# A change to a kernel

A Trainium2 kernel in Tile for eight cores. Each change is traced through the code before it is run; then its result is given, and at the end why.

## The inputs

From the reference program:

~~~python
D_MODEL = 1024
BATCH = 1
SEQ = 1024
DEPTH = 1
CHUNK = 64
SUB = 16
N_SUB = CHUNK // SUB
EPS = 1e-6
A_HEADS = 8
A_DK = 128
A_KEY = A_HEADS * A_DK
A_DV = D_MODEL // A_HEADS
B_HEADS = 4
B_KEY = D_MODEL // 2
B_DK = B_KEY // B_HEADS
B_DV = D_MODEL // B_HEADS
B_RANK = 16
B_GATE_NORM = 16.0
C_HEADS = 8
C_DK = 128
C_KEY = C_HEADS * C_DK
C_DV = D_MODEL // C_HEADS
C_CONV = 4
C_QKV = 2 * C_KEY + D_MODEL
D_FF = 4 * D_MODEL
N_BRANCH = 3
SPLITS = (A_KEY, A_KEY, D_MODEL, D_MODEL,
          B_KEY, B_KEY, D_MODEL, B_RANK, D_MODEL,
          C_QKV, C_HEADS, C_HEADS, D_MODEL,
          N_BRANCH * D_MODEL)
N_IN = 2 * A_KEY + 2 * D_MODEL + 2 * B_KEY + 2 * D_MODEL + B_RANK + C_QKV + 2 * C_HEADS + D_MODEL + N_BRANCH * D_MODEL
kernel_name = 'hybrid_hgrn2_gla_gdn_encoder'
_first_inputs = setup_float32
_narrow_inputs = setup_float32
~~~

The reference program's inputs, by name, type and shape, before any split over the cores:

~~~text
x: bfloat16 [1, 1024, 1024]
ln_mix_pre: bfloat16 [1, 1024]
ln_mix_post: bfloat16 [1, 1024]
ln_mlp_pre: bfloat16 [1, 1024]
ln_mlp_post: bfloat16 [1, 1024]
w_in: bfloat16 [1, 1024, 14368]
hgrn_lb_logits: bfloat16 [1, 1024]
gla_w_gk: bfloat16 [1, 16, 512]
gla_b_gk: bfloat16 [1, 512]
gdn_conv: bfloat16 [1, 4, 3072]
gdn_a_log: bfloat16 [1, 8]
gdn_dt_bias: bfloat16 [1, 8]
hgrn_onorm: bfloat16 [1, 128]
gla_onorm: bfloat16 [1, 256]
gdn_onorm: bfloat16 [1, 128]
w_out: bfloat16 [1, 1024, 1024]
w_up: bfloat16 [1, 1024, 4096]
w_down: bfloat16 [1, 4096, 1024]
~~~

## The kernel

This version passes the check below.

~~~python
from contextlib import ExitStack
import ml_dtypes
import numpy as np
import concourse.bass as bass
import concourse.tile as tile
from concourse import mybir
from concourse.kernels.custom_comms.mesh import (
    tile_mesh_allgather_device,
    tile_mesh_alltoall_device,
)
BF = mybir.dt.bfloat16
F32 = mybir.dt.float32
AF = mybir.ActivationFunctionType
OP = mybir.AluOpType
GROUPS = [list(range(8))]
T = 1024
D = 1024
EPS = 1e-6
NG = 8
C = 128
C_AQ, C_AF, C_AI, C_AG = 0, 1024, 2048, 3072
C_BQ, C_BK, C_BV, C_BGK, C_BG = 4096, 4608, 5120, 6144, 6160
C_CQ, C_CK, C_CV, C_CA, C_CG, C_M = 7184, 8208, 9232, 10256, 10272, 11296
def input_shard_spec():
    eight = ("core_a", "core_b", "hbm")
    return {
        "gla_w_gk": (None, None, ("core_a", "core_b")),
        "gla_b_gk": (None, ("core_a", "core_b")),
        "gdn_a_log": (None, eight),
        "gdn_dt_bias": (None, eight),
    }
def _constants():
    i = np.arange(128)
    j_, i_ = np.meshgrid(i, i, indexing="ij")
    low = j_ < i_
    def lev(s):
        return low & (j_ // (2 * s) == i_ // (2 * s)) & (j_ // s != i_ // s)
    gla = [low & (j_ // 16 != i_ // 16), lev(8), lev(4), lev(2), lev(1), j_ == i_]
    gla = np.stack(gla, 1).reshape(128, -1)
    gdn = np.stack([lev(1 << k).T for k in range(7)], 1).reshape(128, -1)
    ident = np.eye(128)
    upper = (j_ <= i_) * 1.0
    ones = np.ones((128, 128))
    cb = np.concatenate([ident, gdn, upper, ones], 1)
    cf = np.concatenate([upper, ones], 1)
    sel = np.zeros((8, 16))
    for r in range(8):
        sel[r, r] = 1
        sel[r, 8] = r % 2
        sel[r, 9] = 1 - r % 2
    return (
        cb.astype(ml_dtypes.bfloat16),
        cf.astype(np.float32),
        sel.astype(np.float32),
        gla.astype(np.uint8),
    )
def kernel(tc: tile.TileContext, ins: dict, outs: list) -> None:
    nc = tc.nc
    V, A, P, PE = nc.vector, nc.scalar, nc.gpsimd, nc.tensor
    out = outs[0]
    ins = {n: v[:] for n, v in ins.items()}
    X_AX = mybir.AxisListType.X
    x2d = ins["x"][0]
    w_in = ins["w_in"][0]
    def mm(o, lhsT, rhs, start=True, stop=True, **kw):
        return PE.matmul(o, lhsT, rhs, start=start, stop=stop, **kw)
    def flat(a):
        return a.rearrange("p g c -> p (g c)")
    def bc(a, n):
        return a.unsqueeze(2).to_broadcast([128, a.shape[1], n])
    with ExitStack() as es:
        const = es.enter_context(tc.tile_pool(name="const", bufs=1))
        keep = es.enter_context(tc.tile_pool(name="keep", bufs=1))
        np_cb, np_cf, np_sel, np_gm = _constants()
        d_cb = nc.inline_tensor(np_cb, name="cb")
        d_cf = nc.inline_tensor(np_cf, name="cf")
        d_sel = nc.inline_tensor(np_sel, name="sel")
        d_gm = nc.inline_tensor(np_gm, name="gm")
        pid = nc.sync.partition_id()
        pid_a = A.partition_id()
        es.enter_context(tc.block(schedule_with_timeline_sim=True))
        A.preload_act_table_set("natural_log_exp_and_others")
        cb = const.tile([128, np_cb.shape[1]], BF, name="cbt")
        cf = const.tile([128, np_cf.shape[1]], F32, name="cft")
        gm = const.tile([128, 6, 128], mybir.dt.uint8, name="gm")
        sel = const.tile([128, 16], F32, name="selt")
        ident = cb[:, 0:128]
        gdnm = cb[:, 128 : 128 + 896].rearrange("p (l c) -> p l c", l=7)
        upb = cb[:, 1024:1152]
        oneb = cb[:, 1152:1280]
        upf = cf[:, 0:128]
        onef = cf[:, 128:256]
        par = const.tile([128, 32], F32, name="par")
        alog = const.tile([128, 2], BF, name="alog")
        mhalf = const.tile([128, 16], F32, name="mhalf")
        P.memset(mhalf[:], -0.5)
        eps4 = const.tile([128, 1], F32, name="eps4")
        P.memset(eps4[:], EPS * 4)
        yG = keep.tile([128, 8, 128], BF, name="yG")
        yGB = keep.tile([128, 8, 256], BF, name="yGB")
        def rsqrt(o, ss, scale, n, f=1.0):
            V.tensor_scalar(out=o, in0=ss, scalar1=scale / f ** 2, scalar2=EPS / f ** 2, op0=OP.mult, op1=OP.add)
            return P.tensor_tensor(out=o, in0=o, in1=mhalf[:, 0:n], op=OP.pow)
        rg = es.enter_context(tc.tile_pool(name="rg", bufs=2, reuse_waits="tile"))
        gx = es.enter_context(tc.tile_pool(name="gx", bufs=1, reuse_waits="tile"))
        es1 = ExitStack()
        ph = es1.enter_context(tc.tile_pool(name="ph1", bufs=1))
        rot = es1.enter_context(tc.tile_pool(name="rot", bufs=2))
        espj = ExitStack()
        pj = espj.enter_context(tc.psum_pool(name="pj", bufs=2, side="right"))
        iv = es1.enter_context(tc.psum_pool(name="iv", bufs=3))
        sc = es1.enter_context(tc.psum_pool(name="sc", bufs=1))
        gl = es1.enter_context(tc.psum_pool(name="gl", bufs=2))
        wp = es.enter_context(tc.tile_pool(name="wp", bufs=1, side="right", reuse_waits="tile"))
        esx = ExitStack()
        px = esx.enter_context(tc.tile_pool(name="px", bufs=1))
        rx = esx.enter_context(tc.tile_pool(name="rx", bufs=4))
        def ps_pj():
            return pj.tile([128, 512], F32, name="pj")
        def ps_sc():
            return sc.tile([128, 512], F32, name="sc")
        def ps_iv():
            return iv.tile([128, 512], F32, name="iv")
        def ps_gl():
            return gl.tile([128, 512], F32, name="gl")
        def ps_ivb():
            return iv.tile([128, 1024], BF, name="iv")
        W = {}
        def wcols(c0, n, dyn):
            a = w_in[:, bass.ds(pid * 128 + c0, n)] if dyn == 1 else (
                w_in[:, bass.ds((pid // 2) * n + c0, n)] if dyn == 2 else w_in[:, c0 : c0 + n])
            return a.rearrange("(k p) c -> p k c", p=128)
        def loadw(name, cols, tag=None):
            w = wp.tile([128, 8, sum(n for _, n, _ in cols)], BF, name=f"w_{tag or name}")
            o = 0
            for c0, n, dyn in cols:
                nc.sync.dma_start(out=w[:, :, o : o + n], in_=wcols(c0, n, dyn))
                o += n
            W[name] = w
        xts = [px.tile([128, 2, D], BF, name=f"xt{i}") for i in range(4)]
        def loadx(i):
            nc.sync.dma_start(out=xts[i][:], in_=x2d[i * 256 : (i + 1) * 256, :].rearrange("(a p) d -> p a d", p=128))
        loadx(0)
        lnr = px.tile([8, 128], BF, name="lnr")
        nc.scalar.dma_start(out=lnr[:], in_=ins["ln_mix_pre"][0].rearrange("(r c) -> r c", c=128))
        nc.scalar.dma_start(out=cb[:, 0:128], in_=d_cb[:, 0:128])
        nc.scalar.dma_start(out=sel[:], in_=d_sel[bass.ds(pid_a, 1), :].to_broadcast([128, 16]))
        loadx(1)
        loadw("ck", [(C_CK, 128, 1)])
        loadx(2)
        loadx(3)
        loadw("tok", [(C_AI, 128, 1), (C_CA, 16, 0)])
        prow = ph.tile([32, 128], BF, name="prow")
        P.memset(prow[:], 0.0)
        for r0, n, src in (
            (0, 8, ins["ln_mlp_pre"][0].rearrange("(r c) -> r c", c=128)),
            (8, 1, ins["gla_b_gk"]),
        ):
            nc.sync.dma_start(out=prow[r0 : r0 + n, :], in_=src)
        conv = ins["gdn_conv"][0]
        for t in range(3):
            nc.sync.dma_start(
                out=prow[12 + 4 * t : 16 + 4 * t, :],
                in_=conv[:, bass.ds(pid * 128 + t * 1024, 128)],
            )
        wgk = ph.tile([16, 128], BF, name="wgk")
        nc.sync.dma_start(out=wgk[:], in_=ins["gla_w_gk"][0])
        nc.sync.dma_start(out=alog[:, 0:1], in_=ins["gdn_a_log"].to_broadcast([128, 1]))
        nc.sync.dma_start(out=alog[:, 1:2], in_=ins["gdn_dt_bias"].to_broadcast([128, 1]))
        nc.sync.dma_start(out=cf[:], in_=d_cf[:, :])
        loadw("cv", [(C_CV, 128, 1)])
        loadw("cq", [(C_CQ, 128, 1)])
        nc.sync.dma_start(out=cb[:, 128:], in_=d_cb[:, 128:])
        loadw("tokb", [(C_BV, 256, 2), (C_BGK, 16, 0)])
        loadw("bk", [(C_BK, 128, 2)])
        loadw("bq", [(C_BQ, 128, 2)])
        nc.sync.dma_start(out=gm[:].rearrange("p l c -> p (l c)"), in_=d_gm[:, :])
        loadw("af", [(C_AF, 128, 1)], "ck")
        loadw("aq", [(C_AQ, 128, 1)], "cv")
        loadw("gb", [(C_BG, 256, 2), (C_M + 1024, 256, 2)])
        loadw("g", [(C_AG, 128, 1), (C_CG, 128, 1), (C_M, 128, 1), (C_M + 2048, 128, 1)])
        onw = const.tile([128, 512], BF, name="onw")
        for o, c, n in ((0, 128, "hgrn_onorm"), (128, 128, "gdn_onorm"), (256, 256, "gla_onorm")):
            nc.sync.dma_start(out=onw[:, o : o + c], in_=ins[n].to_broadcast([128, c]))
        hT = wp.tile([128, 8, T], BF, name="hT")
        lnT = px.tile([128, 8], F32, name="lnT")
        pln = ps_ivb()
        PE.transpose(pln[:, 0:8], lnr[:, :], cb[0:8, 0:8])
        V.tensor_copy(out=lnT[:], in_=pln[:, 0:8])
        for i in range(8):
            xi = xts[i // 2][:, i % 2, :]
            ss = rx.tile([128, 1], F32, name="ss")
            junk = px.tile([128, D], BF, name="junk")
            A.activation(out=junk[:], in_=xi, func=AF.Square, accum_out=ss[:])
            lnv = rx.tile([128, 1], F32, name="lnv")
            A.activation(out=lnv[:], in_=ss[:], func=AF.Ln, scale=1.0 / D, bias=EPS)
            rs = rx.tile([128, 1], F32, name="rs")
            A.activation(out=rs[:], in_=lnv[:], func=AF.Exp, scale=-0.5)
            dx = rx.tile([128, 128], BF, name="dx")
            V.tensor_scalar(out=dx[:], in0=ident, scalar1=rs[:], scalar2=None, op0=OP.mult)
            for u in range(2):
                pt = ps_iv() if u == 0 else ps_gl()
                for d in range(4):
                    dd = u * 4 + d
                    mm(pt[:, d * 128 : (d + 1) * 128], xi[:, dd * 128 : (dd + 1) * 128], dx[:])
                n = 4 - u
                V.tensor_tensor(
                    out=hT[:, u * 4 : u * 4 + n, i * 128 : (i + 1) * 128],
                    in0=pt[:, 0 : n * 128].rearrange("p (d t) -> p d t", d=n),
                    in1=bc(lnT[:, u * 4 : u * 4 + n], 128), op=OP.mult)
                for d in range(n, 4):
                    dd = u * 4 + d
                    A.activation(out=hT[:, dd, i * 128 : (i + 1) * 128], in_=pt[:, d * 128 : (d + 1) * 128], func=AF.Copy, scale=lnT[:, dd : dd + 1])
        hTo = wp.tile([128, 8, 512], BF, name="hTo")
        A.dma_start(out=hTo[:], in_=hT[:, :, bass.ds((pid_a % 2) * 512, 512)])
        esx.close()
        gd = es1.enter_context(tc.tile_pool(name="gd", bufs=1, reuse_waits="tile"))
        pst = ps_ivb()
        PE.transpose(pst[:, 0:32], prow[:, :], cb[0:32, 0:32])
        V.tensor_copy(out=par[:], in_=pst[:, 0:32])
        dg = ph.tile([128, 12, 128], BF, name="dg")
        for j in range(12):
            V.tensor_scalar(out=dg[:, j, :], in0=ident, scalar1=par[:, 12 + j : 13 + j], scalar2=None, op0=OP.mult)
        def proj(w, half):
            p = ps_pj()
            for k in range(8):
                mm(p[:], w[:, k, :], hT[:, k, half * 512 : (half + 1) * 512], start=(k == 0), stop=(k == 7))
            return p
        def hs(h):
            return slice(h * 512, (h + 1) * 512)
        vtok = ph.tile([128, NG, 128], BF, name="vtok")
        cab = ph.tile([128, NG, 16], F32, name="cab")
        for g0, n in ((0, 3), (3, 3), (6, 2)):
            p = ps_pj()
            for g in range(g0, g0 + n):
                o = (g - g0) * 144
                for k in range(8):
                    mm(p[:, o : o + 144], hT[:, k, g * 128 : (g + 1) * 128], W["tok"][:, k, :], start=(k == 0), stop=(k == 7))
            pv = p[:, 0 : n * 144].rearrange("p (g c) -> p g c", c=144)
            V.tensor_copy(out=cab[:, g0 : g0 + n, :], in_=pv[:, :, 128:144])
            A.copy(out=vtok[:, g0 : g0 + n, :], in_=pv[:, :, 0:128])
        own = sel[:, 0:8].unsqueeze(1).to_broadcast([128, NG, 8])
        ca = ph.tile([128, NG], F32, name="ca")
        cbt = ph.tile([128, NG], F32, name="cbeta")
        for dst, o in ((ca, 0), (cbt, 8)):
            scr8 = rot.tile([128, NG, 8], F32, name="scr8")
            V.tensor_tensor(out=scr8[:], in0=cab[:, :, o : o + 8], in1=own, op=OP.mult)
            V.reduce_sum(out=dst[:], in_=scr8[:], axis=X_AX)
        early = []
        def act_e(**kw):
            early.append(A.activation(**kw))
        beta = ph.tile([128, NG], F32, name="beta")
        act_e(out=beta[:], in_=cbt[:], func=AF.Exp, scale=-1.0)
        V.tensor_scalar(out=beta[:], in0=beta[:], scalar1=1.0, scalar2=None, op0=OP.add)
        V.reciprocal(out=beta[:], in_=beta[:])
        la = ph.tile([128, NG], F32, name="la")
        l1 = ph.tile([128, NG], F32, name="l1")
        l2 = ph.tile([128, NG], F32, name="l2")
        ea = ph.tile([128, 1], F32, name="ea")
        A.activation(out=l1[:], in_=ca[:], func=AF.Abs, bias=alog[:, 1:2])
        V.tensor_scalar(out=l2[:], in0=ca[:], scalar1=alog[:, 1:2], scalar2=0.0, op0=OP.add, op1=OP.max)
        act_e(out=l1[:], in_=l1[:], func=AF.Exp, scale=-1.0)
        act_e(out=l1[:], in_=l1[:], func=AF.Ln, bias=1.0)
        act_e(out=ea[:], in_=alog[:, 0:1], func=AF.Exp)
        V.tensor_tensor(out=l2[:], in0=l2[:], in1=l1[:], op=OP.add)
        V.tensor_scalar(out=la[:], in0=l2[:], scalar1=ea[:], scalar2=-1.0, op0=OP.mult, op1=OP.mult)
        pb = ps_iv()
        mm(pb[:, 0:8], upf, la[:])
        mm(pb[:, 8:16], onef, la[:], skip_group_check=True)
        bt = ph.tile([128, 16], F32, name="bt")
        V.tensor_copy(out=bt[:], in_=pb[:, 0:16])
        nbt = ph.tile([128, NG], F32, name="nbt")
        V.tensor_scalar(out=nbt[:], in0=bt[:, 0:8], scalar1=-1.0, scalar2=None, op0=OP.mult)
        eb = ph.tile([128, NG], F32, name="eb")
        act_e(out=eb[:], in_=bt[:, 0:8], func=AF.Exp)
        al = ph.tile([128, NG], F32, name="al")
        act_e(out=al[:], in_=bt[:, 8:16], func=AF.Exp)
        ek = ph.tile([128, NG], F32, name="ek")
        V.tensor_tensor(out=ek[:], in0=bt[:, 8:16], in1=bt[:, 0:8], op=OP.subtract)
        act_e(out=ek[:], in_=ek[:], func=AF.Exp)
        beb = ph.tile([128, NG], F32, name="beb")
        V.tensor_tensor(out=beb[:], in0=beta[:], in1=eb[:], op=OP.mult)
        nbeta = ph.tile([128, NG], F32, name="nbeta")
        V.tensor_scalar(out=nbeta[:], in0=beta[:], scalar1=-1.0, scalar2=None, op0=OP.mult)
        ebr = gx.tile([128, NG, 128], BF, name="ebr")
        DmB = gd.tile([128, NG, 128], BF, name="DmB")
        DTB = gd.tile([128, NG, 128], BF, name="DTB")
        for hh in range(2):
            h4 = slice(hh * 4, hh * 4 + 4)
            up8 = rg.tile([128, 4, 128], F32, name="Lo")
            for g4 in range(4):
                g = hh * 4 + g4
                V.tensor_scalar(out=up8[:, g4, :], in0=upf, scalar1=la[:, g : g + 1], scalar2=None, op0=OP.mult)
            pbr = ps_iv() if hh == 0 else ps_gl()
            mm(pbr[:], onef, flat(up8[:]))
            DT = rg.tile([128, 4, 128], F32, name="P1")
            Dm = rg.tile([128, 4, 128], F32, name="Zi")
            act_e(out=flat(ebr[:, h4, :]), in_=pbr[:], func=AF.Exp)
            for g4 in range(4):
                g = hh * 4 + g4
                V.tensor_scalar(out=DT[:, g4, :], in0=pbr[:, g4 * 128 : (g4 + 1) * 128], scalar1=nbt[:, g : g + 1], scalar2=0.0, op0=OP.add, op1=OP.min)
                V.tensor_scalar(out=Dm[:, g4, :], in0=pbr[:, g4 * 128 : (g4 + 1) * 128], scalar1=nbt[:, g : g + 1], scalar2=0.0, op0=OP.add, op1=OP.max)
            act_e(out=DTB[:, h4, :], in_=DT[:], func=AF.Exp)
            act_e(out=DmB[:, h4, :], in_=Dm[:], func=AF.Exp, scale=-1.0)
        P.tensor_tensor(out=DTB[:], in0=DTB[:], in1=upb.unsqueeze(1).to_broadcast([128, NG, 128]), op=OP.mult)
        nosync = mybir.DependencyInfo(mybir.DependencyClass.NoSync, mybir.DependencyReason.DATA)
        users = list(early)
        current = [None]
        def act_set(name):
            sw = A.preload_act_table_set(name)
            for u in users:
                tc.add_manual_dep(sw.ins, u.ins.name, nosync, reason="table set")
            users.clear()
            users.append(sw)
            current[0] = sw
        def act_s(**kw):
            i = A.activation(**kw)
            tc.add_manual_dep(i.ins, current[0].ins.name, nosync, reason="table set")
            users.append(i)
            return i
        act_set("silu_and_others")
        raw = {}
        def craw(n):
            t = (gx if n == "cv" else gd).tile([128, T + 4], BF, name=f"raw_{n}")
            P.memset(t[:, 0:4], 0.0)
            for h in range(2):
                p = proj(W[n], h)
                A.copy(out=t[:, 4 + h * 512 : 516 + h * 512], in_=p[:])
            raw[n] = t
        ktok = gd.tile([128, NG, 128], BF, name="ktok")
        vc = gx.tile([128, NG, 128], BF, name="vc")
        qc = gd.tile([128, T], BF, name="qc")
        def conv_tok(n, ti, dst):
            craw(n)
            for hh in range(2):
                p = ps_iv() if n == "ck" else ps_sc()
                for g4 in range(4):
                    for j in range(4):
                        o = 1 + j + (hh * 4 + g4) * 128
                        mm(p[:, g4 * 128 : (g4 + 1) * 128], raw[n][:, o : o + 128], dg[:, ti * 4 + j, :], start=(j == 0), stop=(j == 3))
                act_s(out=flat(dst[:, hh * 4 : hh * 4 + 4, :]), in_=p[:], func=AF.Silu)
        conv_tok("ck", 1, ktok)
        ssk = ph.tile([128, 16], F32, name="ssk")
        rk = ph.tile([128, 16], F32, name="rk")
        for hh in range(2):
            h4 = slice(hh * 4, hh * 4 + 4)
            sq = rot.tile([128, 4, 128], BF, name="Kd")
            V.tensor_tensor(out=sq[:], in0=ktok[:, h4, :], in1=ktok[:, h4, :], op=OP.mult)
            V.reduce_sum(out=ssk[:, h4], in_=sq[:], axis=X_AX)
        i_rk = rsqrt(rk[:, 0:8], ssk[:, 0:8], 1.0, 8)
        ktn = gx.tile([128, NG, 128], BF, name="ktn")
        kn = ph.tile([128, T], BF, name="o_C")
        qkT = gd.tile([128, NG, 256], BF, name="qkT")
        rhs = gd.tile([128, NG, 256], BF, name="rhs")
        LN = gd.tile([128, NG, 128], BF, name="LN")
        V.tensor_tensor(out=ktn[:], in0=ktok[:], in1=bc(rk[:, 0:8], 128), op=OP.mult)
        ptk = ps_ivb()
        for g in range(NG):
            PE.transpose(ptk[:, g * 128 : (g + 1) * 128], ktn[:, g, :], ident)
        A.copy(out=kn[:], in_=ptk[:])
        for hh in range(2):
            h4 = slice(hh * 4, hh * 4 + 4)
            pk = ps_iv()
            for g4 in range(4):
                cc = slice((hh * 4 + g4) * 128, (hh * 4 + g4 + 1) * 128)
                mm(pk[:, g4 * 128 : (g4 + 1) * 128], kn[:, cc], kn[:, cc])
            for g4 in range(4):
                g = hh * 4 + g4
                i_LN = V.scalar_tensor_tensor(out=LN[:, g, :], in0=pk[:, g4 * 128 : (g4 + 1) * 128], scalar=nbeta[:, g : g + 1], in1=DmB[:, g, :], op0=OP.mult, op1=OP.mult)
        Xi = Zi = None
        for li in range(7):
            Lo = rg.tile([128, NG, 128], BF, name="Lo")
            P1 = rg.tile([128, NG, 128], BF, name="P1")
            last = li == 6
            Zn = rg.tile([128, NG, 128], BF, name="Zi") if li else None
            Xn = None if last else rg.tile([128, NG, 128], BF, name="Xi")
            for hh in range(2):
                h4 = slice(hh * 4, hh * 4 + 4)
                idb = ident.unsqueeze(1).to_broadcast([128, 4, 128])
                V.tensor_tensor(out=Lo[:, h4, :], in0=LN[:, h4, :], in1=gdnm[:, li : li + 1, :].to_broadcast([128, 4, 128]), op=OP.mult)
                pp = ps_iv()
                for g4 in range(4):
                    g = hh * 4 + g4
                    mm(pp[:, g4 * 128 : (g4 + 1) * 128], Lo[:, g, :], ident if li == 0 else Zi[:, g, :])
                V.tensor_tensor(out=P1[:, h4, :], in0=pp[:].rearrange("p (g c) -> p g c", g=4), in1=idb, op=OP.add)
                if li == 0:
                    V.tensor_tensor(out=Xn[:, h4, :], in0=Lo[:, h4, :], in1=idb, op=OP.add)
                    continue
                pz = ps_iv()
                for g4 in range(4):
                    g = hh * 4 + g4
                    mm(pz[:, g4 * 128 : (g4 + 1) * 128], Xi[:, g, :], P1[:, g, :])
                A.copy(out=flat(Zn[:, h4, :]), in_=pz[:])
                if not last:
                    pxx = ps_iv()
                    for g4 in range(4):
                        g = hh * 4 + g4
                        mm(pxx[:, g4 * 128 : (g4 + 1) * 128], P1[:, g, :], Xi[:, g, :])
                    A.copy(out=flat(Xn[:, h4, :]), in_=pxx[:])
            Xi, Zi = Xn, (P1 if li == 0 else Zn)
        conv_tok("cv", 2, vc)
        gkr = rot.tile([16, 512], BF, name="kdt")
        p = ps_pj()
        for k in range(8):
            mm(p[0:16, :], W["tokb"][:, k, 256:272], hTo[:, k, :], start=(k == 0), stop=(k == 7))
        V.tensor_copy(out=gkr[:], in_=p[0:16, :])
        craw("cq")
        for h in range(2):
            p = ps_sc()
            for j in range(4):
                o = 1 + j + h * 512
                mm(p[:], dg[:, j, :], raw["cq"][:, o : o + 512], start=(j == 0), stop=(j == 3))
            act_s(out=qc[:, hs(h)], in_=p[:], func=AF.Silu)
        act_set("natural_log_exp_and_others")
        fB = ph.tile([128, 512], F32, name="fB")
        p = ps_sc()
        mm(p[:], wgk[:], gkr[:])
        t1 = rot.tile([128, 512], F32, name="th")
        A.activation(out=t1[:], in_=p[:], func=AF.Abs, bias=par[:, 8:9])
        t2 = rot.tile([128, 512], F32, name="th")
        V.tensor_scalar(out=t2[:], in0=p[:], scalar1=par[:, 8:9], scalar2=0.0, op0=OP.add, op1=OP.min)
        act_s(out=t1[:], in_=t1[:], func=AF.Exp, scale=-1.0)
        act_s(out=t1[:], in_=t1[:], func=AF.Ln, bias=1.0)
        V.tensor_tensor(out=t2[:], in0=t2[:], in1=t1[:], op=OP.subtract)
        act_s(out=fB[:], in_=t2[:], func=AF.Exp, scale=1.0 / 16.0)
        act_set("silu_and_others")
        for hh in range(2):
            h4 = slice(hh * 4, hh * 4 + 4)
            pq = ps_sc()
            for g4 in range(4):
                cc = slice((hh * 4 + g4) * 128, (hh * 4 + g4 + 1) * 128)
                mm(pq[:, g4 * 128 : (g4 + 1) * 128], kn[:, cc], qc[:, cc])
            V.tensor_tensor(out=qkT[:, h4, 128:256], in0=pq[:].rearrange("p (g c) -> p g c", g=4), in1=DTB[:, h4, :], op=OP.mult)
        kB = ph.tile([128, 512], BF, name="kB")
        qB = ph.tile([128, 512], BF, name="qB")
        for w, dst in (("bk", kB), ("bq", qB)):
            p = ps_pj()
            for k in range(8):
                mm(p[:], W[w][:, k, :], hTo[:, k, :], start=(k == 0), stop=(k == 7))
            A.copy(out=dst[:], in_=p[:])
        vB = ph.tile([128, 4, 256], BF, name="vB")
        for g in range(4):
            p = ps_pj()
            for k in range(8):
                mm(p[:, 0:256], hTo[:, k, g * 128 : (g + 1) * 128], W["tokb"][:, k, 0:256], start=(k == 0), stop=(k == 7))
            A.copy(out=vB[:, g, :], in_=p[:, 0:256])
        fA = ph.tile([128, T], F32, name="fA")
        kA = ph.tile([128, T], BF, name="kA")
        qA = ph.tile([128, T], BF, name="qA")
        for h in range(2):
            p = proj(W["af"], h)
            th = rot.tile([128, 512], F32, name="th")
            act_s(out=th[:], in_=p[:], func=AF.Tanh, scale=0.5)
            V.tensor_scalar(out=fA[:, hs(h)], in0=th[:], scalar1=0.5, scalar2=0.5, op0=OP.mult, op1=OP.add)
            V.tensor_scalar(out=kA[:, hs(h)], in0=th[:], scalar1=-0.5, scalar2=0.5, op0=OP.mult, op1=OP.add)
            p = proj(W["aq"], h)
            act_s(out=qA[:, hs(h)], in_=p[:], func=AF.Silu)
        LV = (1, 2, 4, 8, 16, 32, 64)
        sets = []
        for u in range(2):
            Qz, Kz = {}, {}
            for s in LV:
                Qz[s] = ph.tile([128, 512], BF, name=f"Q{s}_{u}")
                P.memset(Qz[s][:].rearrange("p (n h s) -> p n h s", h=2, s=s)[:, :, 0, :], 0.0)
                if s > 1:
                    Kz[s] = ph.tile([128, 512], BF, name=f"K{s}_{u}")
                    P.memset(Kz[s][:].rearrange("p (n h s) -> p n h s", h=2, s=s)[:, :, 1, :], 0.0)
            sets.append((Qz, Kz))
        def gla_levels(hh, q, k, f, u, qe, ke):
            Q, K = sets[u][0], sets[u][1]
            sl = hs(hh)
            Pf = f[:, sl]
            X = rot.tile([128, 512], F32, name="Xs")
            for s in LV:
                nb = 512 // (2 * s)
                def v4(a):
                    return a.rearrange("p (n h s) -> p n h s", h=2, s=s)
                qe.tensor_tensor(out=v4(Q[s][:])[:, :, 1, :], in0=v4(q[:, sl])[:, :, 1, :], in1=v4(Pf)[:, :, 1, :], op=OP.mult)
                if s == 1:
                    P.memset(v4(X[:])[:, :, 1, :], 1.0)
                    P.tensor_copy(out=v4(X[:])[:, :, 0, :], in_=v4(Pf)[:, :, 1, :])
                    P.tensor_tensor(out=v4(Pf)[:, :, 1, :], in0=v4(Pf)[:, :, 1, :], in1=v4(Pf)[:, :, 0, :], op=OP.mult)
                else:
                    ke.tensor_tensor(out=v4(K[s][:])[:, :, 0, :], in0=v4(k[:, sl])[:, :, 0, :], in1=v4(X[:])[:, :, 0, :], op=OP.mult)
                    P.tensor_tensor(
                        out=v4(X[:])[:, :, 0, :], in0=v4(X[:])[:, :, 0, :],
                        in1=v4(Pf)[:, :, 1, s - 1 : s].to_broadcast([128, nb, s]), op=OP.mult)
                    P.tensor_tensor(
                        out=v4(Pf)[:, :, 1, :], in0=v4(Pf)[:, :, 1, :],
                        in1=v4(Pf)[:, :, 0, s - 1 : s].to_broadcast([128, nb, s]), op=OP.mult)
            Qe = rot.tile([128, 512], BF, name="Qe")
            V.tensor_tensor(out=Qe[:], in0=q[:, sl], in1=Pf, op=OP.mult)
            Kd = rot.tile([128, 512], BF, name="Kd")
            V.tensor_tensor(out=Kd[:], in0=k[:, sl], in1=X[:], op=OP.mult)
            return Qe, Kd
        def gla_scores(hh, q, k, f, u, Qe, Kd, states, output):
            Q, K = sets[u][0], sets[u][1]
            sl = hs(hh)
            dec = f[:, sl].rearrange("p (g c) -> p g c", c=C)
            pt = gl.tile([128, 1024], BF, name="gl")
            for g4 in range(4):
                PE.transpose(pt[:, g4 * 128 : (g4 + 1) * 128], Kd[:, g4 * 128 : (g4 + 1) * 128], ident)
            kdt = rot.tile([128, 4, 128], BF, name="kdt")
            A.copy(out=flat(kdt[:]), in_=pt[:, 0:512])
            states(hh, kdt, dec)
            At = rot.tile([128, 4, 128], BF, name="At")
            P.memset(At[:], 0.0)
            kw = dict(skip_group_check=True)
            for l, s in enumerate((16, 8, 4, 2, 1, 0)):
                t = ps_gl()
                kl = k[:, sl] if s <= 1 else K[s]
                ql = q[:, sl] if s == 0 else Q[s]
                for g4 in range(4):
                    c0 = g4 * 128
                    cc = slice(c0, c0 + 128)
                    mm(t[:, cc], kl[:, cc], ql[:, cc], **kw)
                    if s == 16:
                        mm(t[0:32, c0 + 32 : c0 + 64], K[32][:, c0 : c0 + 32], Q[32][:, c0 + 32 : c0 + 64], **kw)
                        mm(t[64:96, c0 + 96 : c0 + 128], K[32][:, c0 + 64 : c0 + 96], Q[32][:, c0 + 96 : c0 + 128], **kw)
                        mm(t[0:64, c0 + 64 : c0 + 128], K[64][:, c0 : c0 + 64], Q[64][:, c0 + 64 : c0 + 128], **kw)
                V.copy_predicated(out=At[:], mask=gm[:, l : l + 1, :].to_broadcast([128, 4, 128]), data=t[:].rearrange("p (g c) -> p g c", g=4))
            output(hh, Qe, At)
        def states_A(hh, kdt, dec):
            ph_ = ps_gl()
            n4 = 4 if hh == 0 else 3
            for g4 in range(n4):
                mm(ph_[:, g4 * 128 : (g4 + 1) * 128], kdt[:, g4, :], vtok[:, hh * 4 + g4, :])
            for g4 in range(n4):
                g = hh * 4 + g4
                V.scalar_tensor_tensor(
                    out=SA[:, g + 1, :], in0=SA[:, g, :], scalar=dec[:, g4, C - 1 : C],
                    in1=ph_[:, g4 * 128 : (g4 + 1) * 128], op0=OP.mult, op1=OP.add)
        po_A, i_po = [None], [None]
        def output_A(hh, Qe, At):
            po = ps_gl()
            for g4 in range(4):
                cc = slice(g4 * 128, (g4 + 1) * 128)
                mm(po[:, cc], Qe[:, cc], SA[:, hh * 4 + g4, :], start=True, stop=False)
                i_po[0] = mm(po[:, cc], At[:, g4, :], vtok[:, hh * 4 + g4, :], start=False, stop=True)
            if hh == 0:
                evac_o(po, hh, o_raw["A"], ss_o["A"])
                rsqrt(rA[:, 0:4], ss_o["A"][:, 0:4], 1.0 / 128, 4, 0.5)
            po_A[0] = po
        got_s0 = [None]
        def states_B(hh, kdt, dec):
            cd = ph.tile([128, 4], F32, name="cd")
            V.tensor_copy(out=cd[:, 0:1], in_=sel[:, 8:9])
            for g in range(3):
                V.tensor_tensor(out=cd[:, g + 1 : g + 2], in0=cd[:, g : g + 1], in1=dec[:, g, C - 1 : C], op=OP.mult)
            for g2 in range(2):
                ph_ = ps_gl()
                for u in range(2):
                    mm(ph_[:, u * 256 : (u + 1) * 256], kdt[:, g2 * 2 + u, :], vB[:, g2 * 2 + u, :])
                for u in range(2):
                    g = g2 * 2 + u
                    V.scalar_tensor_tensor(
                        out=SB[:, g + 1, :], in0=SB[:, g, :], scalar=dec[:, g, C - 1 : C],
                        in1=ph_[:, u * 256 : (u + 1) * 256], op0=OP.mult, op1=OP.add)
            ends = ph.tile([128, 8, 256], BF, name="ends")
            tile_mesh_allgather_device(tc, ends[:], SB[:, 4, :], "R p f -> S p R f", replica_groups=GROUPS)
            S0 = ph.tile([128, 256], BF, name="S0")
            got_s0[0] = nc.sync.dma_start(out=S0[:], in_=ends[:, bass.ds((pid // 2) * 2, 1), :].rearrange("p a f -> p (a f)"))
            for g in range(4):
                V.scalar_tensor_tensor(out=SB[:, g, :], in0=S0[:], scalar=cd[:, g : g + 1], in1=SB[:, g, :], op0=OP.mult, op1=OP.add)
        def output_B(hh, Qe, At):
            for g2 in range(2):
                po = ps_gl()
                for u in range(2):
                    g = g2 * 2 + u
                    cc = slice(g * 128, (g + 1) * 128)
                    oc = slice(u * 256, (u + 1) * 256)
                    mm(po[:, oc], Qe[:, cc], SB[:, g, :], start=True, stop=False)
                    mm(po[:, oc], At[:, g, :], vB[:, g, :], start=False, stop=True)
                A.copy(out=flat(oB[:, g2 * 2 : g2 * 2 + 2, :]), in_=po[:])
                for u in range(2):
                    junk = rot.tile([128, 256], BF, name="jo")
                    A.activation(out=junk[:], in_=po[:, u * 256 : (u + 1) * 256], func=AF.Square, accum_out=ssB[:, g2 * 2 + u : g2 * 2 + u + 1])
        def evac_o(po, hh, o_raw, ss):
            A.copy(out=flat(o_raw[:, hh * 4 : hh * 4 + 4, :]), in_=po[:])
            sumsq4(po, hh, ss)
        def sumsq4(po, hh, ss):
            for g4 in range(4):
                junk = rot.tile([128, 128], BF, name="jo")
                A.activation(out=junk[:], in_=po[:, g4 * 128 : (g4 + 1) * 128], func=AF.Square, accum_out=ss[:, hh * 4 + g4 : hh * 4 + g4 + 1])
        o_raw = {n: ph.tile([128, NG, 128], BF, name=f"o_{n}") for n in "AC"}
        ss_o = {n: ph.tile([128, NG], F32, name=f"ss_{n}") for n in "AC"}
        oB = ph.tile([128, 4, 256], BF, name="o_B")
        ssB = ph.tile([128, 4], F32, name="ssB")
        rA = ph.tile([128, NG], F32, name="rA")
        SA = ph.tile([128, NG, 128], BF, name="S_A")
        P.memset(SA[:, 0, :], 0.0)
        SB = ph.tile([128, 5, 256], BF, name="S_B")
        P.memset(SB[:, 0, :], 0.0)
        Gt = ph.tile([128, NG, 256], BF, name="Gt")
        GtB = ph.tile([128, 4, 256], BF, name="GtB")
        def gate_any(h_, w, dst, onorm):
            p = ps_pj()
            for k in range(8):
                mm(p[:], h_[:, k, :], w[:, k, :], start=(k == 0), stop=(k == 7))
            s1 = rot.tile([128, 256], BF, name="s1")
            act_s(out=s1[:], in_=p[:, 0:256], func=AF.Silu)
            t1 = rot.tile([128, 256], BF, name="t1")
            act_s(out=t1[:], in_=p[:, 256:512], func=AF.Tanh, scale=0.5)
            V.scalar_tensor_tensor(out=t1[:], in0=t1[:], scalar=1.0, in1=s1[:], op0=OP.add, op1=OP.mult)
            V.tensor_tensor(out=dst, in0=t1[:], in1=onorm, op=OP.mult)
        def gate(g):
            gate_any(hT[:, :, g * 128 : (g + 1) * 128], W["g"], Gt[:, g, :], onw[:, 0:256])
        def gate_B(g):
            gate_any(hTo[:, :, g * 128 : (g + 1) * 128], W["gb"], GtB[:, g, :], onw[:, 256:512])
        qd = gd.tile([128, T], BF, name="raw_ck")
        gla_scores(0, qB, kB, fB, 0, *gla_levels(0, qB, kB, fB, 0, V, V), states_B, output_B)
        lv0 = gla_levels(0, qA, kA, fA, 1, P, P)
        for li in range(7):
            gate_B(li) if li < 4 else gate(li - 4)
            if li == 3:
                x_own = wp.tile([128, D], BF, name="w_ck")
                bc_mix = wp.tile([128, D], BF, name="w_cv")
                bc_mlp = wp.tile([128, D], BF, name="w_cq")
                wout = [wp.tile([128, 8, 512], BF, name=n) for n in ("w_gb", "hTo")]
                with tc.issue_after(got_s0[0].ins):
                    for h in range(2):
                        nc.sync.dma_start(out=wout[h][:], in_=ins["w_out"][0][:, h * 512 : h * 512 + 512].rearrange("(k p) c -> p k c", p=128))
                    nc.sync.dma_start(out=x_own[:], in_=x2d[bass.ds(pid * 128, 128), :])
                    nc.sync.dma_start(out=bc_mix[:], in_=ins["ln_mix_post"].to_broadcast([128, D]))
                    nc.sync.dma_start(out=bc_mlp[:], in_=ins["ln_mlp_post"].to_broadcast([128, D]))
        psq = ps_iv()
        for hh in range(2):
            sq = rot.tile([128, 4, 128], BF, name="Kd")
            A.activation(out=flat(sq[:]), in_=qc[:, hs(hh)], func=AF.Square)
            for g4 in range(4):
                mm(psq[:, hh * 4 + g4 : hh * 4 + g4 + 1], sq[:, g4, :], oneb[:, 0:1], skip_group_check=True)
        V.tensor_copy(out=ssk[:, 8:16], in_=psq[:, 0:8])
        rsqrt(rk[:, 8:16], ssk[:, 8:16], 1.0, 8)
        rB = ph.tile([128, 4], F32, name="rB")
        rsqrt(rB[:], ssB[:], 1.0 / (128 * 256), 4, 0.5 * 128 ** -0.5)
        ptb = ps_ivb()
        for g in range(4):
            yb = rot.tile([128, 256], BF, name="yB")
            V.scalar_tensor_tensor(out=yb[:], in0=oB[:, g, :], scalar=rB[:, g : g + 1], in1=GtB[:, g, :], op0=OP.mult, op1=OP.mult)
            for j in range(2):
                PE.transpose(ptb[:, g * 256 + j * 128 : g * 256 + (j + 1) * 128], yb[:, j * 128 : (j + 1) * 128], ident)
        yTB = ph.tile([128, 8, 256], BF, name="ends")
        for half in range(2):
            A.activation(out=flat(yTB[:, half * 4 : half * 4 + 4, :]), in_=ptb[:], func=AF.Copy, scale=sel[:, 9 - half : 10 - half])
        tile_mesh_alltoall_device(tc, yGB[:], yTB[:], replica_groups=GROUPS)
        lv1 = gla_levels(1, qA, kA, fA, 0, V, P)
        gla_scores(0, qA, kA, fA, 1, *lv0, states_A, output_A)
        def after(i, first):
            tc.add_manual_dep(i.ins, first.ins.name, nosync, reason="order")
        i_rhs = V.tensor_tensor(out=rhs[:, :, 128:256], in0=ktn[:], in1=bc(beb[:], 128), op=OP.mult)
        after(i_rhs, i_LN)
        after(P.tensor_tensor(out=rhs[:, :, 0:128], in0=vc[:], in1=bc(beta[:], 128), op=OP.mult), i_rk)
        after(P.tensor_tensor(out=qkT[:, :, 0:128], in0=ktn[:], in1=bc(ek[:], 128), op=OP.mult), i_rk)
        after(P.tensor_tensor(out=qd[:], in0=qc[:], in1=flat(ebr[:]), op=OP.mult), i_rk)
        uC = gd.tile([128, NG, 128], BF, name="DmB")
        wC = gd.tile([128, NG, 128], BF, name="DTB")
        for g2 in range(4):
            p = ps_iv()
            for u in range(2):
                g = g2 * 2 + u
                mm(p[:, u * 256 : (u + 1) * 256], Zi[:, g, :], rhs[:, g, :])
            for o, dst in ((128, wC), (0, uC)):
                A.copy(out=dst[:, g2 * 2 : g2 * 2 + 2, :], in_=p[:].rearrange("p (g c) -> p g c", g=2)[:, :, o : o + 128])
        GT = gd.tile([128, NG, 128], BF, name="ktok")
        QeC = gd.tile([128, NG, 128], BF, name="LN")
        for g2 in range(4):
            p = ps_iv()
            for u in range(2):
                g = g2 * 2 + u
                mm(p[:, u * 256 : (u + 1) * 256], wC[:, g, :], qkT[:, g, :])
            for u in range(2):
                g = g2 * 2 + u
                V.scalar_tensor_tensor(out=GT[:, g, :], in0=ident, scalar=al[:, g : g + 1], in1=p[:, u * 256 : u * 256 + 128], op0=OP.mult, op1=OP.subtract)
                V.tensor_tensor(out=QeC[:, g, :], in0=qd[:, g * 128 : (g + 1) * 128], in1=p[:, u * 256 + 128 : u * 256 + 256], op=OP.subtract)
        rC = ph.tile([128, NG], F32, name="rC")
        s2 = ph.tile([128, NG], F32, name="s2")
        sC = ph.tile([128, NG], F32, name="sC")
        V.tensor_scalar(out=sC[:], in0=rk[:, 8:16], scalar1=128 ** -0.5, scalar2=None, op0=OP.mult)
        V.tensor_tensor(out=s2[:], in0=sC[:], in1=sC[:], op=OP.mult)
        SC = gd.tile([128, NG, 128], BF, name="raw_cq")
        P.memset(SC[:, 0, :], 0.0)
        for hh in range(2):
            for g4 in range(4):
                g = hh * 4 + g4
                if g == NG - 1:
                    continue
                p = ps_iv()
                mm(p[:, 0:128], qkT[:, g, 0:128], uC[:, g, :], start=True, stop=(g == 0))
                if g > 0:
                    mm(p[:, 0:128], GT[:, g, :], SC[:, g, :], start=False, stop=True)
                A.copy(out=SC[:, g + 1, :], in_=p[:, 0:128])
            po = ps_iv()
            for g4 in range(4):
                g = hh * 4 + g4
                oc = slice(g4 * 128, (g4 + 1) * 128)
                mm(po[:, oc], QeC[:, g, :], SC[:, g, :], start=True, stop=False)
                mm(po[:, oc], qkT[:, g, 128:256], uC[:, g, :], start=False, stop=True)
            evac_o(po, hh, o_raw["C"], ss_o["C"])
            h4 = slice(hh * 4, hh * 4 + 4)
            V.tensor_tensor(out=rC[:, h4], in0=ss_o["C"][:, h4], in1=s2[:, h4], op=OP.mult)
            rsqrt(rC[:, h4], rC[:, h4], 1.0 / 128, 4, 0.5)
            V.tensor_tensor(out=rC[:, h4], in0=rC[:, h4], in1=sC[:, h4], op=OP.mult)
        gla_scores(1, qA, kA, fA, 0, *lv1, states_A, output_A)
        for g in range(3, 8):
            gate(g)
        wups = {}
        def load_up(w, f):
            nc.sync.dma_start(out=w, in_=ins["w_up"][0][:, f * 512 : (f + 1) * 512].rearrange("(k p) c -> p k c", p=128))
            wups[f] = [w[:, :, u * 128 : (u + 1) * 128] for u in range(4)]
        def load_up4(f, slots):
            ws = []
            for u, (pool, n) in enumerate(slots):
                w = pool.tile([128, D + 4 if n == "raw_cv" else D], BF, name=n)[:, 0:D].rearrange("p (k c) -> p k c", k=8)
                nc.sync.dma_start(out=w, in_=ins["w_up"][0][:, f * 512 + u * 128 : f * 512 + (u + 1) * 128].rearrange("(k p) c -> p k c", p=128))
                ws.append(w)
            wups[f] = ws
        with tc.issue_after(got_s0[0].ins):
            load_up(wp.tile([128, 8, 512], BF, name="w_g")[:], 0)
            load_up4(3, [(gx, "raw_cv"), (gx, "ebr"), (gx, "vc"), (gx, "ktn")])
            load_up4(4, [(rg, "P1"), (rg, "P1"), (rg, "Lo"), (rg, "Lo")])
            load_up4(5, [(rg, "Zi"), (rg, "Zi"), (rg, "Xi"), (rg, "Xi")])
        espj.close()
        big = es.enter_context(tc.psum_pool(name="big", bufs=1, side="right", reuse_waits="tile"))
        pm = [big.tile([128, 512], F32, name=f"pm{h}") for h in range(2)]
        h4 = slice(4, 8)
        i_pA = V.tensor_tensor(out=o_raw["A"][:, h4, :], in0=po_A[0][:].rearrange("p (g c) -> p g c", g=4), in1=Gt[:, h4, 0:128], op=OP.mult)
        act_set("sqrt_and_others")
        sumsq4(po_A[0], 1, ss_o["A"])
        i_sq = act_s(out=rA[:, h4], in_=ss_o["A"][:, h4], func=AF.Sqrt, scale=4.0 / 128, bias=eps4[:])
        V.reciprocal(out=rA[:, h4], in_=rA[:, h4])
        yT = ph.tile([128, 8, 128], BF, name="GtB")
        for hh in range(2):
            h4 = slice(hh * 4, hh * 4 + 4)
            pt = ps_iv()
            oc, oa = o_raw["C"][:, h4, :], o_raw["A"][:, h4, :]
            i_c = V.tensor_tensor(out=oc, in0=oc, in1=Gt[:, h4, 128:256], op=OP.mult)
            if hh == 1:
                after(i_c, i_pA)
            else:
                V.tensor_tensor(out=oa, in0=oa, in1=Gt[:, h4, 0:128], op=OP.mult)
            for rr_, o in ((rC, oc), (rA, oa)):
                for g4 in range(4):
                    g = hh * 4 + g4
                    dgn = rot.tile([128, 128], BF, name="yA", bufs=8)
                    if rr_ is rC and hh == 0:
                        A.activation(out=dgn[:], in_=ident, func=AF.Copy, scale=rr_[:, g : g + 1])
                    else:
                        V.tensor_scalar(out=dgn[:], in0=ident, scalar1=rr_[:, g : g + 1], scalar2=None, op0=OP.mult)
                    i_y = mm(pt[:, g4 * 128 : (g4 + 1) * 128], o[:, g4, :], dgn[:], start=(rr_ is rC and g4 == 0), stop=rr_ is rA, skip_group_check=True)
                    if rr_ is rC and g4 == 0:
                        i_first = i_y
                    else:
                        after(i_y, i_first)
            after(A.copy(out=flat(yT[:, h4, :]), in_=pt[:]), i_sq)
        yB2 = ph.tile([128, 8, 128], BF, name="o_B")
        yv = yGB[:].rearrange("p (h u) (j t) -> p h u j t", u=2, j=2)
        P.tensor_tensor(out=yB2[:].rearrange("p (h j) t -> p h j t", j=2), in0=yv[:, :, 0], in1=yv[:, :, 1], op=OP.add)
        tile_mesh_alltoall_device(tc, yG[:], yT[:], replica_groups=GROUPS)
        for h in range(2):
            for k in range(8):
                i_b = mm(pm[h][:], yB2[:, k, :], wout[h][:, k, :], start=(k == 0), stop=False)
                after(i_b, i_y if h == 1 else i_po[0])
        es1.close()
        p2 = es.enter_context(tc.tile_pool(name="ph2", bufs=1, reuse_waits="tile"))
        r2 = es.enter_context(tc.tile_pool(name="rot2", bufs=2, reuse_waits="tile"))
        upp = es.enter_context(tc.psum_pool(name="upp", bufs=4))
        upd = es.enter_context(tc.psum_pool(name="upd", bufs=1))
        mark = p2.tile([1, 16], BF, name="mark")
        got = nc.sync.dma_start(out=mark[:], in_=yG[0:1, 0, 0:16])
        wdn = p2.tile([128, 32, D], BF, name="wdn")
        with tc.issue_after(got.ins):
            wu12 = wp.tile([128, 2, 8, 512], BF, name="hT")
            for f in (1, 2):
                load_up(wu12[:, f - 1], f)
            for f in range(6, 8):
                load_up(p2.tile([128, 8, 512], BF, name=f"wup{f}")[:], f)
            for k in range(8):
                nc.sync.dma_start(out=wdn[:, k * 4 : (k + 1) * 4, :], in_=ins["w_down"][0][k * 512 : (k + 1) * 512, :].rearrange("(k p) c -> p k c", p=128))
        def halves(h):
            return slice(h * 512, (h + 1) * 512)
        def sumsq(src, dst):
            junk = r2.tile([128, 512], BF, name="junk2")
            A.activation(out=junk[:], in_=src, func=AF.Square, accum_out=dst)
        rs = p2.tile([128, 1], F32, name="rs_mix")
        ssm = p2.tile([128, 2], F32, name="ssm")
        pw = p2.tile([128, D], F32, name="pw")
        for h in range(2):
            for k in range(8):
                mm(pm[h][:], yG[:, k, :], wout[h][:, k, :], start=False, stop=(k == 7))
            sumsq(pm[h][:], ssm[:, h : h + 1])
            if h == 0:
                V.tensor_scalar(out=ssm[:, 0:1], in0=ssm[:, 0:1], scalar1=1.0 / D, scalar2=EPS, op0=OP.mult, op1=OP.add)
            else:
                act_s(out=rs[:], in_=ssm[:, 1:2], func=AF.Sqrt, scale=1.0 / D, bias=ssm[:, 0:1])
            V.tensor_tensor(out=pw[:, halves(h)], in0=pm[h][:], in1=bc_mix[:, halves(h)], op=OP.mult)
        V.reciprocal(out=rs[:], in_=rs[:])
        x1b = p2.tile([128, D], BF, name="x1b")
        x1 = p2.tile([128, D], F32, name="x1")
        h2T = p2.tile([128, 8, 128], BF, name="h2T")
        for h in range(2):
            V.scalar_tensor_tensor(out=x1b[:, halves(h)], in0=pw[:, halves(h)], scalar=rs[:], in1=x_own[:, halves(h)], op0=OP.mult, op1=OP.add)
            pt = upp.tile([128, 1024], BF, name="up")
            for d in range(4):
                PE.transpose(pt[:, d * 128 : (d + 1) * 128], x1b[:, (h * 4 + d) * 128 : (h * 4 + d + 1) * 128], ident)
            if h == 1:
                i_h2 = V.tensor_tensor(out=h2T[:, 4:8, :], in0=pt[:, 0:512].rearrange("p (d t) -> p d t", d=4), in1=bc(par[:, 4:8], 128), op=OP.mult)
            else:
                for d in range(4):
                    dd = h * 4 + d
                    A.activation(out=h2T[:, dd, :], in_=pt[:, d * 128 : (d + 1) * 128], func=AF.Copy, scale=par[:, dd : dd + 1])
        for h in range(2):
            i_x1 = V.scalar_tensor_tensor(out=x1[:, halves(h)], in0=pw[:, halves(h)], scalar=rs[:], in1=x_own[:, halves(h)], op0=OP.mult, op1=OP.add)
            after(i_x1, i_h2)
        ssx = p2.tile([128, 2], F32, name="ssx")
        rr = p2.tile([128, 1], F32, name="rr")
        rr2 = p2.tile([128, 1], F32, name="rr2")
        uT = p2.tile([128, 32, 128], BF, name="uT")
        for i4, f4 in enumerate((3, 4, 5, 0, 1, 2, 6, 7)):
            pu = upp.tile([128, 512], F32, name="up")
            n = 4 if i4 == 0 else 8
            for k0 in range(0, 8, n):
                for u in range(4):
                    for k in range(k0, k0 + n):
                        st = (k == 0 and u == 0) if i4 == 0 else k == 0
                        i_u = mm(pu[:, u * 128 : (u + 1) * 128], wups[f4][u][:, k, :], h2T[:, k, :], start=st, stop=(k == 7), skip_group_check=True)
                        if i4 == 0 and st:
                            i_u0 = i_u
                        elif i4 == 0:
                            after(i_u, i_u0)
            rl = r2.tile([128, 512], BF, name="rl")
            V.tensor_scalar(out=rl[:], in0=pu[:], scalar1=0.0, scalar2=None, op0=OP.max)
            A.activation(out=flat(uT[:, f4 * 4 : f4 * 4 + 4, :]), in_=rl[:], func=AF.Square)
            if i4 == 0:
                for h in range(2):
                    sumsq(x1[:, halves(h)], ssx[:, h : h + 1])
                V.tensor_tensor(out=rr[:], in0=ssx[:, 0:1], in1=ssx[:, 1:2], op=OP.add)
                V.tensor_scalar(out=rr[:], in0=rr[:], scalar1=1.0 / D, scalar2=EPS, op0=OP.mult, op1=OP.add)
                V.reciprocal(out=rr[:], in_=rr[:])
                V.tensor_tensor(out=rr2[:], in0=rr[:], in1=rr[:], op=OP.mult)
                V.tensor_scalar(out=rr2[:], in0=rr2[:], scalar1=1.0 / D, scalar2=None, op0=OP.mult)
        pd = [upd.tile([128, 512], F32, name=f"pd{h}") for h in range(2)]
        order = [(k, h) for k in range(24) for h in range(2)] + [(k, h) for h in range(2) for k in range(24, 32)]
        for k, h in order:
            mm(pd[h][:], uT[:, k, :], wdn[:, k, halves(h)], start=(k == 0), stop=(k == 31))
        ssd = p2.tile([128, 2], F32, name="ssd")
        sd = p2.tile([128, 1], F32, name="sd")
        pw = p2.tile([128, D], F32, name="pw")
        for h in range(2):
            sumsq(pd[h][:], ssd[:, h : h + 1])
            if h == 0:
                V.tensor_scalar(out=ssd[:, 0:1], in0=ssd[:, 0:1], scalar1=rr2[:], scalar2=EPS, op0=OP.mult, op1=OP.add)
                V.scalar_tensor_tensor(out=pw[:, 0:512], in0=pd[0][:], scalar=rr[:], in1=bc_mlp[:, 0:512], op0=OP.mult, op1=OP.mult)
            else:
                act_s(out=sd[:], in_=ssd[:, 1:2], func=AF.Sqrt, scale=rr2[:], bias=ssd[:, 0:1])
        V.reciprocal(out=sd[:], in_=sd[:])
        mine = p2.tile([128, 2, 512], BF, name="mine")
        every = wp.tile([128, 2, 8, 512], BF, name="hT")
        for h in range(2):
            if h == 1:
                i_pw = V.scalar_tensor_tensor(out=pw[:, halves(1)], in0=pd[1][:], scalar=rr[:], in1=bc_mlp[:, halves(1)], op0=OP.mult, op1=OP.mult)
                after(i_pw, i_mine)
            i_mine = V.scalar_tensor_tensor(out=mine[:, h, :], in0=pw[:, halves(h)], scalar=sd[:], in1=x1[:, halves(h)], op0=OP.mult, op1=OP.add)
        with tc.collective(replica_groups=GROUPS, shared_outs=[every[:]], sems=2) as cc:
            for h in range(2):
                cc.remote_dma_broadcast_einops(every[:, h], mine[:, h, :], remote_sem=cc.sems[h], repeat="R p f -> S p R f")
            for h in range(2):
                cc.wait_inc(cc.sems[h], 16, acquire=[every[:, h]])
        for h in range(2):
            nc.sync.dma_start(out=out[0][:, halves(h)].rearrange("(r p) f -> p r f", p=128), in_=every[:, h])
~~~

## The check

Each version is built for the chip and then run in the instruction-level simulator with its race detector on. The run must end, and the outputs must be finite and agree with the reference within bounds. A version can fail by a data race, a semaphore race, a deadlock, NaN or inf, wrong values, a read of memory that it has not written, or a refusal by the build. The simulator fills memory that was never written with NaN and refuses most reads of bytes that still belong to an earlier tile. Tile gives a tile its slot at its first write; tiles of one tag take their slots in the order in which the code first writes them, while other ready work may be reordered; a deadlock over slots is found when the kernel is built.

## Change 1, to the kernel above

~~~diff
--- before.py
+++ after.py
@@ -718,6 +718,7 @@
             load_up(wp.tile([128, 8, 512], BF, name="w_g")[:], 0)
             load_up4(3, [(gx, "raw_cv"), (gx, "ebr"), (gx, "vc"), (gx, "ktn")])
             load_up4(4, [(rg, "P1"), (rg, "P1"), (rg, "Lo"), (rg, "Lo")])
+            load_up4(1, [(wp, "w_af"), (wp, "w_aq"), (wp, "w_bk"), (wp, "w_bq")])
             load_up4(5, [(rg, "Zi"), (rg, "Zi"), (rg, "Xi"), (rg, "Xi")])
         espj.close()
         big = es.enter_context(tc.psum_pool(name="big", bufs=1, side="right", reuse_waits="tile"))
@@ -769,11 +770,10 @@
         got = nc.sync.dma_start(out=mark[:], in_=yG[0:1, 0, 0:16])
         wdn = p2.tile([128, 32, D], BF, name="wdn")
         with tc.issue_after(got.ins):
-            wu12 = wp.tile([128, 2, 8, 512], BF, name="hT")
-            for f in (1, 2):
-                load_up(wu12[:, f - 1], f)
-            for f in range(6, 8):
-                load_up(p2.tile([128, 8, 512], BF, name=f"wup{f}")[:], f)
+            wu26 = wp.tile([128, 2, 8, 512], BF, name="hT")
+            load_up(wu26[:, 0], 2)
+            load_up(wu26[:, 1], 6)
+            load_up(p2.tile([128, 8, 512], BF, name="wup7")[:], 7)
             for k in range(8):
                 nc.sync.dma_start(out=wdn[:, k * 4 : (k + 1) * 4, :], in_=ins["w_down"][0][k * 512 : (k + 1) * 512, :].rearrange("(k p) c -> p k c", p=128))
         def halves(h):
@@ -815,7 +815,7 @@
         rr = p2.tile([128, 1], F32, name="rr")
         rr2 = p2.tile([128, 1], F32, name="rr2")
         uT = p2.tile([128, 32, 128], BF, name="uT")
-        for i4, f4 in enumerate((3, 4, 5, 0, 1, 2, 6, 7)):
+        for i4, f4 in enumerate((1, 3, 4, 5, 0, 2, 6, 7)):
             pu = upp.tile([128, 512], F32, name="up")
             n = 4 if i4 == 0 else 8
             for k0 in range(0, 8, n):
~~~

### Trace

1. Hunks.
 - Hunk 1 adds `load_up4(1, [(wp, "w_af"), (wp, "w_aq"), (wp, "w_bk"), (wp, "w_bq")])`: four [128, 1024] bf16 tiles in pool `wp`, between the loads of blocks 4 and 5 on the sync queue.
 - Hunk 2 puts blocks 2 and 6 in the `hT` slot, keeps `wup7` in `p2`, and drops `wup6`.
 - Hunk 3 makes the order (1, 3, 4, 5, 0, 2, 6, 7).

2. Is every block loaded once and under the index that is read? `w_g` gives 0, the new line 1, `wu26` 2 and 6, gx 3, rg 4 and 5, and `wup7` 7. All eight keys of `wups` exist before the up loop.

3. Do shapes hold? For pool `wp`, `n` is not "raw_cv", so each tile is D = 1024 wide and is viewed as p, k=8, c=128. The source columns are `f * 512 + u * 128`: for f=1, 512, 640, 768 and 896. The consumer `wups[f4][u][:, k, :]` gets [128, 128], the same form as blocks 3 to 5.

4. Do the four tags name existing slots? `loadw` names tiles `f"w_{tag or name}"`. `loadw("bk", ...)` and `loadw("bq", ...)` make `w_bk` and `w_bq`, 8·128·2 = 2048 bytes each, so two are reuse. But `loadw("af", [(C_AF, 128, 1)], "ck")` makes `w_ck`, and `loadw("aq", ..., "cv")` makes `w_cv`. No line makes `w_af` or `w_aq`. These two are new tags, and `wp` has bufs=1, so the pool grows by 2·2048 = 4096 bytes.

5. The reused tags: the last readers of `w_bk` and `w_bq` are the `mm(p[:], W[w][:, k, :], hTo[...])` of kB and qB, well before the new DMAs in program order. The new tiles wait for the release of those, and the readers do not depend on the new tiles. No cycle arises here.

6. Does `wp` have 4096 bytes spare? It is opened in phase 1 beside `ph`, `rot` and `gd`, and stays open to the end. Bytes per partition, small tiles rounded up to 32:
 - const: 2560+1024+768+64+128+32+64+32+1024 = 5696.
 - keep: 2048+4096 = 6144.
 - rg: four tags of 2048, two bufs = 16384.
 - gx: 3·2048+2080 = 8224.
 - gd: DmB, DTB, ktok, qc, LN 10240; raw_ck, raw_cq 4160; qkT, rhs 8192; = 22592.
 - rot: 256+1024+1024+2048+2048+1024+1024+4·512 = 10496, doubled 20992; yA 8·256 = 2048; = 23040.

7. ph1, by parts:
 - prow, wgk, dg, vtok, cab: 6144. Twenty-two tiles of 32: 704. bt, ssk, rk: 192.
 - o_C, fB, kB+qB, vB: 8192. fA, kA, qA: 8192.
 - Q tiles 14 · 1024 = 14336; K tiles 12 · 1024 = 12288.
 - ends 4096, S0 512, o_A and o_B 4096, S_A 2048, S_B 2560, Gt 4096, GtB 2048: 19456.
 - Sum: 69504.

8. wp before: w_ck, w_cv, w_cq, w_bk, w_bq 10240; w_tok 2304; w_tokb 4352; w_gb, w_g, hTo 24576; hT 16384; = 57856. Phase 1 total: 5696+6144+16384+8224+69504+23040+22592+57856 = 209440. The Trainium skill's SBUF page gives 224 KiB active less 16 KiB of DMA scratch, about 208 KiB, or 212992 bytes. The slack was 3552 bytes. With 4096 more the total is 213536, over by 544.

9. Could the count be too high by 544? Unrounded small tiles (alog, eps4, ea, cd, ssB, rB, and the 2056-byte raw tiles) save about 230 bytes at most. The overrun stays. px and rx need 20128, less than gd's 22592, and close first, so they do not decide. The saved `wup6` lies in `p2`, opened after `es1.close()`, so its 8 KiB does not help phase 1.

10. Remaining places. With i4 = 0 now block 1, `st` is true only at k=0, u=0: one start clears the bank's bits and the other columns overwrite. That holds for any block. `order` for the down matmuls reads all of `uT` 0..31, each written by some trip. `every` takes the `hT` slot after blocks 2 and 6 are read.

11. Weighing: indices, PSUM and dependencies close. The first fault is at build time, where pool `wp` with two unintended new tags pushes phase 1 past the SBUF limit by about half a KiB. The forecast is a refusal for space; the uncertainty is the exact usable limit and how the builder lays out the pools.

Verdict before the run: the build refuses it (chance of passing: 13 in 100).

### Result

The version was refused by the build.

~~~text
ValueError: Not enough space for pool "gd" with 22.0625 kb per partition, max_allocated=0 in MemoryType.SB. There was 21.375 kb per partition left
Pool allocated at kernel.py:254
~~~

## Trying a fix

Steps 4 and 8 found this fault: the new tags `w_af` and `w_aq` take 4096 bytes in `wp`. The message puts `gd` at 22.0625 kb with 21.375 kb left, 704 bytes short. The repair needs existing, finished slots: `w_tok` and `w_tokb`; `w_ck` and `w_cv` hold `x_own` and `bc_mix`.

~~~diff
--- before.py
+++ after.py
@@ -719,5 +719,5 @@
             load_up4(3, [(gx, "raw_cv"), (gx, "ebr"), (gx, "vc"), (gx, "ktn")])
             load_up4(4, [(rg, "P1"), (rg, "P1"), (rg, "Lo"), (rg, "Lo")])
-            load_up4(1, [(wp, "w_af"), (wp, "w_aq"), (wp, "w_bk"), (wp, "w_bq")])
+            load_up4(1, [(wp, "w_tok"), (wp, "w_tokb"), (wp, "w_bk"), (wp, "w_bq")])
             load_up4(5, [(rg, "Zi"), (rg, "Zi"), (rg, "Xi"), (rg, "Xi")])
         espj.close()
~~~

Four existing tags return 4096 bytes, so the 704-byte shortage becomes 3392 bytes to spare. Slots `w_tok` (2304 bytes) and `w_tokb` (4352) each hold a 2048-byte tile, and their readers, the `vtok`, `gkr` and `vB` matmuls, precede the load. The new risk is a smaller tile in a larger slot; `qd` in `raw_ck` already does that. A fault behind the refusal remains possible, but block indices and the PSUM start look sound. Chance of passing: 88 in 100.

The patched version passed the check.

The run confirms that the patched version builds and agrees with the reference; it was not run on a chip. The patch cures the fault and keeps all of the change. The 4096 bytes that the try counts come from the two renamed entries alone, as `w_bk` and `w_bq` existed already. Two tiles in `p2`, after `es1.close()`, would be another place, with later loads. The spare bytes are derived, not measured.

## Why change 1 failed

The deciding rule is Tile's: tiles of one tag share that pool's slots, the tag is by default the tile's name, and each new name in `wp` adds a slot. The limit comes from the message. Before the change, every later tile in `wp` took a name already made in phase 1, so the pool did not grow while `gd` had to fit beside it.

On a chip. The build refuses this version, so no program exists and nothing reaches a chip.

The trace in hindsight. The forecast was right. Step 4 decided it, finding that "No line makes `w_af` or `w_aq`"; step 8 added up the cost. Step 8's "over by 544", which step 11 repeats as "about half a KiB", is false: the message gives 22592 − 21888 = 704. Its "slack was 3552" is likewise 3392. The printed tiles do recount to 209440 before the change and 213536 after, so 160 bytes below 212992 are taken by something the printed lines do not show, or the limit is that much lower. The message's 22.0625 KiB for `gd` equals the trace's 22592, which settles the rounding doubt of step 9 for that pool. The refused version never ran what steps 5 and 10 argue. The patched version ran with step 10's order and PSUM start and with the reuse of `w_bk` and `w_bq` in step 5, and passed.

To carry over. When a tile is moved into a slot meant for reuse, check the tag under which the old tile was really made, here the third argument of `loadw`. A tag that no other line makes, in a pool held open across phases, adds its bytes to the fullest phase too; the build refuses the kernel only where that phase has no room for them.
